# A change to a kernel

A Trainium2 kernel in Tile. Each change is traced through the code before it is run; then its result is given, and at the end why.

## The inputs

From the reference program:

~~~python
D_MODEL = 1024
BATCH = 1
SEQ = 2048
DEPTH = 1
CHUNK = 64
N_LEFT_CHUNKS = 8
HEAD_DIM = 64
D_ATT = 3 * D_MODEL // 8
D_RET = 3 * D_MODEL // 8
D_CONV = D_MODEL - D_ATT - D_RET
D_MIX = D_ATT + D_CONV + D_RET
H_ATT = D_ATT // HEAD_DIM
H_RET = D_RET // HEAD_DIM
CONV_K = 31
REL_CLIP = 128
D_FF = 4 * D_MODEL
D_PLE = 256
ROPE_THETA = 10000.0
EPS = 1e-6
SPLIT_SIZES = [D_ATT, D_ATT, D_ATT, 2 * D_CONV, D_RET, D_RET, D_RET, D_RET]
D_IN = sum(SPLIT_SIZES)
kernel_name = "hymba_style_chunk_causal_hybrid_trunk"
_first_inputs = setup_inputs
_narrow_inputs = setup_inputs
~~~

The reference program's inputs, by name, type and shape:

~~~text
x: float32 [1, 2048, 1024]
p: float32 [1, 1, 2048, 256]
norm_mix_g: float32 [1, 1024]
w_in: float32 [1, 1024, 3200]
qn_g: float32 [1, 64]
kn_g: float32 [1, 64]
rel_bias: float32 [1, 6, 257]
conv_w: float32 [1, 31, 256]
conv_b: float32 [1, 256]
conv_ln_g: float32 [1, 256]
conv_ln_b: float32 [1, 256]
conv_pw_w: float32 [1, 256, 256]
conv_pw_b: float32 [1, 256]
ret_gn_g: float32 [1, 384]
w_o: float32 [1, 1024, 1024]
norm_ffn_g: float32 [1, 1024]
w1: float32 [1, 1024, 4096]
w2: float32 [1, 4096, 1024]
norm_ple_g: float32 [1, 1024]
w_pg: float32 [1, 1024, 1024]
w_ple: float32 [1, 256, 1024]
~~~

## The kernel

This version passes the check below. Parts that the changes do not touch are left out, as marked.

~~~python
import math
from contextlib import ExitStack
import numpy as np
import concourse.bass as bass
import concourse.tile as tile
from concourse import mybir
from concourse.masks import make_identity
from concourse._compat import with_exitstack
F32 = mybir.dt.float32
F32R = mybir.dt.float32r
AF = mybir.ActivationFunctionType
ALU = mybir.AluOpType
AX = mybir.AxisListType
P = 128
D = 1024
S = 2048
T = 512
NB = S // T
NT = T // P
KT = D // P
HD = 64
NH = 6
NPAIR = NH // 2
NTAP = 31
DC = 256
DFF = 4096
EPS = 1e-6
UNIT = 1024
HALF = 512
AHEAD = 1500
LATE = -2000
AT, RT = (2, 4, 6), (3, 5, 7)
@with_exitstack
def trunk(ctx, tc, a, out):
    nc = tc.nc
    V, A, G = nc.vector, nc.scalar, nc.gpsimd
    clk, posn = [0.0], [0.0]
    class PE:
        @staticmethod
        def matmul(o, x, y, start, stop):
            n = y.shape[-1]
            clk[0] += max(n, 256) / 2400.0 if y.dtype == F32R else max(4 * n, 512) / 2400.0
            tc.keep_in_program_order(nc.tensor.matmul(o, x, y, start=start, stop=stop))
        @staticmethod
        def transpose(o, x, i):
            clk[0] += 256 / 2400.0
            tc.keep_in_program_order(nc.tensor.transpose(o, x, i))
    cpool = ctx.enter_context(tc.tile_pool(name="const", bufs=1))
    sp = ctx.enter_context(tc.tile_pool(name="sp", bufs=1))
    ps = ctx.enter_context(tc.tile_pool(name="ps", bufs=1, space=bass.MemoryType.PSUM))
    def ctile(name, shape, src=None, dt=F32):
        t = cpool.tile(shape, dt, tag=name, name=name)
        if src is not None:
            nc.sync.dma_start(t, src)
        return t
    def stile(tag, bufs, shape, name=None, dt=F32):
        return sp.tile(list(shape), dt, tag=tag, name=name or tag, bufs=bufs)
    def rawt(name):
        return stile("raw", 2, [P, UNIT], name)
    def whalf(name):
        return stile("w", 9, [P, 2, HALF], name, F32R)
    def big(name, slot):
        return stile(f"big{slot}", 1, [P, 8, T], name, F32R)
    def anat(name):
        return stile("anat", 4, [P, 512], name)
    def rnat(name):
        return stile("rnat", 4, [P, 512], name)
    def etmp(name):
        return stile("et", 4, [P, 256], name)
    def tmp(name, n):
        return stile("t", 4, [P, n], name)
    def kv(name, shape=(P, 512), dt=F32):
        return stile("kv", 17, shape, name, dt)
    def cv(name, dt=F32, n=T):
        return stile("cv", 5, [P, n], name, dt)
    def accb():
        return ps.tile([P, 512], F32, tag="acc", name="acc", bufs=2)
    def sb2(name):
        return ps.tile([P, 1024], F32, tag="s", name=name, bufs=2)
    def rbank(name):
        return ps.tile([P, 512], F32, tag="r", name=name, bufs=1)
    def pob(name):
        return ps.tile([P, NT, P], F32, tag="po", name=name, bufs=1)
    def f(t):
        return t.bitcast(F32)
    cnt = [0]
    def wunit(src, n=HALF):
        r = []
        with tc.high_priority(offset=AHEAD):
            raw = rawt("raw")
            nc.sync.dma_start(raw[:, : 2 * n], src)
            for c in range(2):
                w = whalf("w")
                x = raw[:, c * n : c * n + n]
                A.activation(w[:, 0, :n], x, AF.Copy)
                cnt[0] += 1
                eng = G if cnt[0] % 2 else V
                eng.tensor_tensor(w[:, 1, :n], x, f(w[:, 0, :n]), ALU.subtract)
                r.append(w)
        return r
    def wnat(srcs, n=HALF):
        ws = [w for s in srcs for w in wunit(s, n)]
        return lambda k: (ws[k][:, 0, :n], ws[k][:, 1, :n])
    def wstat(src):
        ws = wunit(src)
        return lambda k: tuple(ws[k // 4][:, i, (k % 4) * P : (k % 4) * P + P] for i in range(2))
    def mm3(o, x, y, start, stop):
        PE.matmul(o, x[0], y[0], start=start, stop=False)
        PE.matmul(o, x[0], y[1], start=False, stop=False)
        PE.matmul(o, x[1], y[0], start=False, stop=stop)
    def cost(n):
        return 3 * n / 2400.0
    def mm3s(o, x, y, start, stop):
        c = cost(o.shape[-1]) / 3
        PE.matmul(o, x[0], y[0], start=start, stop=False)
        yield c
        PE.matmul(o, x[0], y[1], start=False, stop=False)
        yield c
        PE.matmul(o, x[1], y[0], start=False, stop=stop)
    def gemm(items, nk, lag, lhs, rhs, n, evac):
        items = list(items)
        banks = {}
        for step in range((len(items) - 1) * lag + nk):
            for i, it in enumerate(items):
                k = step - i * lag
                if 0 <= k < nk:
                    if k == 0:
                        banks[i] = accb()
                    yield from mm3s(banks[i][:, :n], lhs(it, k), rhs(it, k), k == 0, k == nk - 1)
                    if k == nk - 1:
                        evac(it, banks.pop(i))
                    yield cost(n) / 3
    def tok(xh, xl, k0=0):
        return lambda t, k: (xh[:, k0 + k, t * P : t * P + P], xl[:, k0 + k, t * P : t * P + P])
    def stationary(w, nk, hi, lo, o):
        for k in range(nk):
            mm3(o, w(k), (hi(k), lo(k)), k == 0, k == nk - 1)
    def rstd(o, var, n):
        G.tensor_tensor(o, var, nhalf[:, :n], ALU.pow)
    def split_tr(b, hi, lo, scale):
        A.activation(hi, b, AF.Copy, scale=scale)
        V.scalar_tensor_tensor(lo, b, scale, f(hi), ALU.mult, ALU.subtract)
    def stat_steps(w, nk, hi, lo, o, n):
        for k in range(nk):
            yield from mm3s(o, w(k), (hi(k), lo(k)), k == 0, k == nk - 1)
            yield cost(n) / 3
    def sumsq(halves, junk, ss, t):
        for j in range(2):
            A.activation(junk[j], halves[j], AF.Square, scale=1.0 / 32.0, accum_out=ss[:, 2 * t + j : 2 * t + j + 1])
    def meansq(ss, c=0, n=NT):
        v = ss[:, : 2 * NT].rearrange("p (t j) -> p t j", j=2)[:, c : c + n]
        o = ss[:, 2 * NT + c : 2 * NT + c + n]
        V.scalar_tensor_tensor(o, v[:, :, 1], EPS, v[:, :, 0], ALU.add, ALU.add)
        return o
    def norm_tr(h, gidx, c, j, hi, lo):
        b = sb2("ntr")
        x = slice(c * 256, c * 256 + 256)
        for k in range(4):
            for i in range(2):
                PE.transpose(b[:, k * 256 + i * P : k * 256 + i * P + P], h[2 * c + i][j][:, k * P : k * P + P], ident)
        for k in range(4):
            g = ng[:, gidx, 4 * j + k : 4 * j + k + 1]
            split_tr(b[:, k * 256 : k * 256 + 256], hi[:, 4 * j + k, x], lo[:, 4 * j + k, x], g)
    def hstats(h, ss, t):
        junk = [tmp("junk", 512) for _ in range(2)]
        A.activation(junk[0], h[t][0], AF.Square, scale=1.0 / 32.0, accum_out=ss[:, 2 * t : 2 * t + 1])
        V.tensor_tensor_reduce(junk[1], h[t][1], h[t][1], 1.0 / D, 0.0, ALU.mult, ALU.add, ss[:, 2 * t + 1 : 2 * t + 2])
    cur = {}
    W = dict(qk=0.5, qs=1.5, st=2.6, ss=0.3, ts=1.3, vo=1.2, oo=1.2, r1=1.6, r2=1.2, r3=1.0, r4=3.0, c1=3.0, c2=1.0, c3=0.6)
    NFH = 3
    def xnorm(blk):
        xh, xl = big("xh", 0), big("xl", 1)
        cur["x"] = xh, xl
        tk = slice(blk * T, blk * T + T)
        ss = stile("xss", 1, [P, 40])
        def stats(t):
            x = [(anat if blk else rnat)("xs") for _ in range(2)]
            with tc.high_priority(offset=AHEAD):
                for j in range(2):
                    nc.sync.dma_start(x[j], a["x"][blk * T + t * P : blk * T + t * P + P, j * 512 : j * 512 + 512])
            sumsq(x, x, ss, t)
        for k in range(KT):
            raw = anat("xraw")
            with tc.high_priority(offset=AHEAD):
                nc.sync.dma_start(raw, a["xT"][k][:, tk])
            split_tr(raw, xh[:, k], xl[:, k], ng[:, 0, k : k + 1])
            yield
        for t in range(NT):
            stats(t)
            yield
        r = ss[:, 12:16]
        rstd(r, meansq(ss), NT)
        rk = ss[:, 16:40].rearrange("p (t n) -> p t n", n=NH)
        V.tensor_tensor(rk, kdec.unsqueeze(1).to_broadcast([P, NT, NH]),
                        r.unsqueeze(2).to_broadcast([P, NT, NH]), ALU.mult)
        cur["r"], cur["rk"] = r, rk
        yield
    def rbcast():
        b = rbank("rb")
        for t in range(NT):
            dg = stile("rk", 1, [P, P], "dg")
            V.tensor_scalar(dg, ident, cur["r"][:, t : t + 1], None, ALU.mult)
            PE.matmul(b[:, t * P : t * P + P], ones, dg, start=True, stop=True)
        R = cv("R")
        A.activation(R, b[:, :T], AF.Copy)
        return R
    def conv_proj(blk):
        xh, xl = cur["x"]
        hi, lo = (lambda k: xh[:, k]), (lambda k: xl[:, k])
        gls = []
        def sigmoid(b):
            sig = tmp("sig", T)
            V.tensor_tensor(sig, b, cur["R"], ALU.mult)
            A.activation(sig, sig, AF.Sigmoid)
            G.tensor_tensor(sig, sig, cur["R"], ALU.mult)
            return sig
        def glu(c, b, sig):
            gl = cv("gl", n=T + NTAP - 1)
            V.tensor_copy(gl[:, : NTAP - 1], hist[:, c])
            V.tensor_tensor(gl[:, NTAP - 1 :], b, sig, ALU.mult)
            V.tensor_copy(hist[:, c], gl[:, T:])
            gls.append(gl)
        if blk == 0:
            ss = [sb2("cvp") for _ in range(2)]
            bs = [s[:, i * 512 : i * 512 + 512] for s in ss for i in range(2)]
            for i in range(4):
                yield from stat_steps(cur["w"][i], KT, hi, lo, bs[i], T)
            cur["R"] = rbcast()
            for c in range(2):
                glu(c, bs[2 * c + 1], sigmoid(bs[2 * c]))
        else:
            for c in range(2):
                b = accb()
                yield from stat_steps(wstat(a["wc"][2 * c]), KT, hi, lo, b, T)
                if c == 0:
                    cur["R"] = rbcast()
                sig = sigmoid(b)
                b = accb()
                yield from stat_steps(wstat(a["wc"][2 * c + 1]), KT, hi, lo, b, T)
                glu(c, b, sig)
        ys = []
        with tc.high_priority(offset=LATE):
            for c in range(2):
                gl = gls[c]
                y = cv("y")
                V.tensor_scalar(y, gl[:, :T], cw[:, c, 0:1], cvec[:, 0, c : c + 1], ALU.mult, ALU.add)
                for j in range(1, NTAP):
                    V.scalar_tensor_tensor(y, gl[:, j : j + T], cw[:, c, j : j + 1], y, ALU.mult, ALU.add)
                ys.append(y)
        cur["ys"] = ys
    def conv_mix(limit):
        ys = cur["ys"]
        mh, ml = mix()
        z = [cv("z") for _ in range(2)]
        for u in range(2):
            b = rbank("cvt")
            b2 = b.rearrange("p (t n) -> p t n", n=DC)
            s6 = stile("s6", 2, [P, 20])
            for i in range(2):
                t = 2 * u + i
                for c in range(2):
                    PE.transpose(b2[:, i, c * P : c * P + P], ys[c][:, t * P : t * P + P], ident)
                V.bn_stats(s6[:, 6 * i : 6 * i + 6], b2[:, i])
                V.bn_aggr(s6[:, 12 + 2 * i : 14 + 2 * i], s6[:, 6 * i : 6 * i + 6])
            mv = s6[:, 12:16].rearrange("p (t c) -> p t c", c=2)
            V.tensor_scalar(s6[:, 16:18], mv[:, :, 1], EPS, None, ALU.add)
            rstd(s6[:, 18:20], s6[:, 16:18], 2)
            for i in range(2):
                V.tensor_scalar(z[u][:, i * DC : i * DC + DC], b2[:, i], s6[:, 12 + 2 * i : 13 + 2 * i],
                                s6[:, 18 + i : 19 + i], ALU.subtract, ALU.mult)
            yield W["c1"]
        pw = wnat([a["pw"]], DC)
        hl = []
        for c in range(2):
            b = rbank("cvb")
            for t in range(NT):
                PE.transpose(b[:, t * P : t * P + P], z[t // 2][:, (t % 2) * DC + c * P : (t % 2) * DC + c * P + P], ident)
            A.activation(ys[c], b, AF.Silu, bias=cvec[:, 2, c : c + 1], scale=cvec[:, 1, c : c + 1])
            yh, yl = cv("yh", F32R), cv("yl", F32R)
            A.activation(yh, ys[c], AF.Copy)
            V.tensor_tensor(yl, ys[c], f(yh), ALU.subtract)
            hl.append((yh, yl))
            yield W["c2"]
        yield W["c3"]
        while posn[0] < limit:
            yield 0.1
        for c in range(2):
            b = rbank("cpw")
            w = lambda k: tuple(x[:, c * P : c * P + P] for x in pw(k))
            for k in range(2):
                for _ in mm3s(b, w(k), hl[k], k == 0, k == 1):
                    yield 0
                yield 0
            bias = cvec[:, 3, c : c + 1]
            A.activation(mh[:, c], b, AF.Identity, bias=bias)
            V.scalar_tensor_tensor(ml[:, c], b, bias, f(mh[:, c]), ALU.add, ALU.subtract)
            yield W["c2"]
    def att_proj(p):
        xh, xl = cur["x"]
        r = cur["r"]
        nats = [None] * NT
        v = kv("v", (P, NT, P))
        cur["an", p], cur["v", p] = nats, v
        def evac(t, b):
            n = anat("an")
            raw, sq = etmp("qk"), etmp("sq")
            rt = r[:, t : t + 1]
            A.activation(raw, b[:, :256], AF.Copy, scale=rt)
            A.activation(v[:, t], b[:, 256:384], AF.Copy, scale=rt)
            A.activation(sq, raw, AF.Square)
            ss = stile("ass", 4, [P, 12])
            V.tensor_reduce(ss[:, 0:4], sq.rearrange("p (g d) -> p g d", d=HD), AX.X, ALU.add)
            V.tensor_scalar(ss[:, 4:8], ss[:, 0:4], 1.0 / HD, EPS, ALU.mult, ALU.add)
            rstd(ss[:, 8:12], ss[:, 4:8], 4)
            G.tensor_tensor(n.rearrange("p (g r d) -> p g r d", r=2, d=HD),
                            raw.rearrange("p (g d) -> p g d", d=HD).unsqueeze(2).to_broadcast([P, 4, 2, HD]),
                            ss[:, 8:12].unsqueeze(2).unsqueeze(3).to_broadcast([P, 4, 2, HD]), ALU.mult)
            nats[t] = n
        rhs = wnat(a["wa"][p], 384)
        yield from gemm(range(NT), KT, 4, tok(xh, xl), lambda t, k: rhs(k), 384, evac)
    def mix():
        if "m" not in cur:
            cur["m"] = big("mh", 2), big("ml", 3)
        return cur["m"]
    def att_mix(p):
        nats, v = cur["an", p], cur["v", p]
# ... lines 327 to 352 left out
        def scores(t, h):
# ... lines 354 to 370 left out
            return s, pt, c0 // P, n // P
        def trans(t, h, s, pt, g0, nch):
            n = nch * P
            for c in range(nch):
# ... lines 375 to 381 left out
        def values(t, h, pT, g0, nch):
            hr = slice(h * HD, h * HD + HD)
            for c in range(nch):
                g = g0 + c
                vv = vprev[:, g] if g < 4 else v[:, g - 4]
                PE.matmul(po[:, t, hr], pT[:, c * P : c * P + P], vv[:, hr], start=(c == 0), stop=(c == nch - 1))
                yield 0
        th = [(t, h) for t in range(NT) for h in range(2)]
        sc, rdy, pv = {}, {}, None
        for i in range(2):
            sc[i] = scores(*th[i])
# ... lines 393 to 410 left out
        mh, ml = mix()
# ... lines 412 to 422 left out
    def ret_proj(blk, p):
        xh, xl = cur["x"]
        r, rk = cur["r"], cur["rk"]
# ... lines 426 to 430 left out
        nats = [None] * NT
        cur["rn", p] = nats
        def evac(t, b):
            n = rnat("rn")
            raw, rb = etmp("rqk"), etmp("rb")
            rt = r[:, t : t + 1]
            A.activation(raw, b[:, :256], AF.Copy, scale=rt)
            for h in range(2):
                x = slice(256 + h * HD, 256 + h * HD + HD)
                A.activation(n[:, x], b[:, x], AF.Copy, scale=rk[:, t, 2 * p + h : 2 * p + h + 1])
            A.activation(n[:, 384:], b[:, 384:], AF.Copy, scale=rt)
            bc = lambda x, m: x.unsqueeze(1).to_broadcast([P, m, 32])
            r4 = raw.rearrange("p (g s d) -> p g s d", s=2, d=32)
            b4 = rb.rearrange("p (g s d) -> p g s d", s=2, d=32)
            V.tensor_tensor(b4[:, :, 0], r4[:, :, 1], bc(cs[:, t, 32:64], 4), ALU.mult)
            V.tensor_tensor(b4[:, :, 1], r4[:, :, 0], bc(cs[:, t, 64:], 4), ALU.mult)
            V.tensor_tensor(n[:, :256].rearrange("p (g d) -> p g d", d=32), raw.rearrange("p (g d) -> p g d", d=32),
                            bc(cs[:, t, :32], 8), ALU.mult)
            G.tensor_tensor(n[:, :256], n[:, :256], rb, ALU.add)
            nats[t] = n
        rhs = wnat(a["wr"][p])
        yield from gemm(range(NT), KT, 4, tok(xh, xl), lambda t, k: rhs(k), 512, evac)
    def ret_mix(p):
        nats = cur["rn", p]
        o = stile("ro", 1, [P, NT, P])
        for t in range(NT):
            A.activation(nats[t][:, 384:], nats[t][:, 384:], AF.Silu)
        for t in range(NT):
            n = nats[t]
            s = rbank("rs")
            for j in range(2):
                PE.transpose(s[:, j * P : j * P + P], n[:, j * P : j * P + P], ident)
            kT = stile("rk", 1, [P, P])
# ... lines 464 to 503 left out
        mh, ml = mix()
# ... lines 505 to 509 left out
    def wo_a(blk):
        mh, ml = mix()
        h = [[None, None] for _ in range(NT)]
        cur["h"] = h
        def evac(it, b):
            t, half = it
            V.tensor_tensor(h[t][half], h[t][half], b, ALU.add)
        for half in range(2):
            rhs = wnat([a["w_o"][half][u] for u in range(3)])
            with tc.high_priority(offset=AHEAD):
                for t in range(NT):
                    h[t][half] = kv("h")
                    nc.sync.dma_start(h[t][half], a["x"][blk * T + t * P : blk * T + t * P + P, half * 512 : half * 512 + 512])
            yield from gemm([(t, half) for t in range(NT)], 6, 3, lambda it, k: tok(mh, ml)(it[0], k),
                            lambda it, k: rhs(k), 512, evac)
    def wo_b():
        mh, ml = mix()
        h = cur["h"]
        def evac(it, b):
            t, half = it
            V.tensor_tensor(h[t][half], h[t][half], b, ALU.add)
        rhs = [wnat([a["w_o"][half][3]]) for half in range(2)]
        yield from gemm([(t, half) for t in range(NT) for half in range(2)], 2, 1,
                        lambda it, k: tok(mh, ml, 6)(it[0], k), lambda it, k: rhs[it[1]](k), 512, evac)
        del cur["m"]
    def norm2():
        h = cur["h"]
        xh, xl = big("xh", 0), big("xl", 1)
        cur["x2"] = xh, xl
        for c in range(2):
            for j in range(2):
                norm_tr(h, 1, c, j, xh, xl)
                yield 0
    def norm2_stats():
        ss = stile("nss", 1, [P, 16])
        cur["r2"] = ss[:, 12:16]
        for t in range(NT):
            hstats(cur["h"], ss, t)
            yield
        V.reciprocal(ss[:, 12:16], meansq(ss))
        yield
    def ffn_act(hid, j, b, x):
        r = tmp("r", T)
        s = tmp("sqr", T)
        A.activation(r[:, x], b, AF.Relu)
        G.tensor_tensor(s[:, x], r[:, x], r[:, x], ALU.mult)
        A.activation(hid[:, j, x], r[:, x], AF.Square)
        V.tensor_tensor(hid[:, 4 + j, x], s[:, x], f(hid[:, j, x]), ALU.subtract)
    def ffn1(g):
        hid = big("hid", 2 + g % 2)
        cur["hid", g] = hid
        js = list(range(4))
        if g == 0:
            ws = [wstat(a["w1"][j]) for j in range(NFH)]
            for c in range(2):
                x = slice(c * 256, c * 256 + 256)
                for j in range(NFH):
                    b = accb()
                    for k in range(KT):
                        xh, xl = cur["x2"]
                        yield from mm3s(b[:, :256], ws[j](k), (xh[:, k, x], xl[:, k, x]), k == 0, k == KT - 1)
                        yield cost(256) / 3
                    ffn_act(hid, j, b[:, :256], x)
            js = js[NFH:]
        xh, xl = cur["x2"]
        for j in js:
            b = accb()
            yield from stat_steps(wstat(a["w1"][4 * g + j]), KT, lambda k: xh[:, k], lambda k: xl[:, k], b, T)
            ffn_act(hid, j, b, slice(0, T))
    def ffn2(g, last):
        h, hid = cur["h"], cur["hid", g]
        lhs = lambda it, k: tuple(hid[:, 4 * i + k, it[0] * P : it[0] * P + P] for i in range(2))
        def evac(it, b):
            t, half = it
            V.scalar_tensor_tensor(h[t][half], b, cur["r2"][:, t : t + 1], h[t][half], ALU.mult, ALU.add)
        src = a["w2"][g]
        if last:
            rhs = [wnat(src[half]) for half in range(2)]
            yield from gemm([(t, half) for t in range(NT) for half in range(2)], 4, 4, lhs,
                            lambda it, k: rhs[it[1]](k), 512, evac)
        else:
            for half in range(2):
                rhs = wnat(src[half])
                yield from gemm([(t, half) for t in range(NT)], 4, 4, lhs, lambda it, k: rhs(k), 512, evac)
    def late(slots):
        h = cur["h"]
        xh, xl = big("xh", slots[0]), big("xl", slots[1])
        cur["x3"] = xh, xl
        ss = stile("nss", 1, [P, 16])
        for c in range(2):
            for j in range(2):
                norm_tr(h, 2, c, j, xh, xl)
                yield
        for t in range(NT):
            hstats(h, ss, t)
            yield
        rstd(ss[:, 12:16], meansq(ss), NT)
        cur["r3"] = ss[:, 12:16]
        yield
    def gate(blk, half):
        xh, xl = cur["x3"]
        h = cur["h"]
        b0 = blk * T
        if half == 0:
            pt = []
            with tc.high_priority(offset=AHEAD):
                for k in range(2):
                    raw = tmp("praw", T)
                    nc.sync.dma_start(raw, a["pT"][k][:, b0 : b0 + T])
                    ph, pl = f(anat("ph")).bitcast(F32R), f(anat("pl")).bitcast(F32R)
                    A.activation(ph, raw, AF.Copy)
                    G.tensor_tensor(pl, raw, f(ph), ALU.subtract)
                    pt.append((ph, pl))
            cur["pt"] = pt
        pt = cur["pt"]
        w = wnat([a["w_ple"][half]])
        emb = []
        for t in range(NT):
            if t % 2 == 0:
                s = sb2("ple")
            o = s[:, (t % 2) * 512 : (t % 2) * 512 + 512]
            x = slice(t * P, t * P + P)
            for k in range(2):
                yield from mm3s(o, (pt[k][0][:, x], pt[k][1][:, x]), w(k), k == 0, k == 1)
                yield cost(512) / 3
            emb.append(o)
        sl = slice(half * 512, half * 512 + 512)
        def evac(t, b):
            gt = tmp("gate", 512)
            A.activation(gt, b, AF.Sigmoid, scale=cur["r3"][:, t : t + 1])
            V.tensor_tensor(gt, gt, emb[t], ALU.mult)
            G.tensor_tensor(h[t][half], h[t][half], gt, ALU.add)
            nc.sync.dma_start(out[b0 + t * P : b0 + t * P + P, sl], h[t][half])
        rhs = wnat(a["w_pg"][half])
        yield from gemm(range(NT), KT, 4, tok(xh, xl), lambda t, k: rhs(k), 512, evac)
    kvc = [(None, None)] * NPAIR
    ng_ = DFF // 512
    segs, start = [], {}
    total = [0.0]
    def seg(name, gen, c):
        start[name] = (total[0], c)
        segs.append(gen)
        total[0] += c
# ... lines 653 to 668 left out
    for half in range(2):
        seg(("gate", NB - 1, half), lambda half=half: gate(NB - 1, half), cP + 8 * cost(512))
    tasks = []
    AS, RS, CS, CE, RE = 0.25, 0.1, 0.3, 0.3, 0.6
    def at(name, frac):
        s, c = start[name]
        return s + frac * c
    def spread(n, t0, t1):
        return [t0 + (t1 - t0) * i / (n - 1) for i in range(n)]
    def place(gen, ts):
        tasks.append([ts, gen, None])
    chains = [[], []]
    def chain(i, gen, start, end):
        chains[i].append([start, end, gen, None, 0.0])
    L = NB - 1
    for b in range(NB):
        if b:
            place(lambda b=b: xnorm(b), spread(13, at(("g2", b - 1, 6), 0.05), at(("g2", b - 1, 7), 0.8)))
            place(lambda: late((2, 3)), spread(9, at(("conv", b), 0.02), at(("conv", b), 0.95)))
        cw_at = ("ap", b, 0) if b else ("rp", b, 0)
        chain(1, lambda e=at(cw_at, 0.75): conv_mix(e), at(cw_at, CS), at(("ap", b, 1), CE))
        for p in range(NPAIR):
            nxt = ("rp", b, p + 1) if p < 2 else ("wob", b)
            chain(0, lambda p=p: att_mix(p), at(("rp", b, p), AS), at(nxt, 0.0))
            chain(1, lambda p=p: ret_mix(p), at(("ap", b, p + 1), RS) if p < 2 else at(("woa", b), RS / 2),
                  at(nxt, RE if p < 2 else 0.0))
        place(norm2, [at(("wob", b), 0.7), at(("wob", b), 0.82), at(("g1", b, 0), 0.005), at(("g1", b, 0), 0.05)])
        place(norm2_stats, spread(5, at(("g1", b, 0), 0.6), at(("g1", b, 1), 0.7)))
    place(lambda: late((0, 1)), [at(("g2", L, 7), x) for x in (0.6, 0.75)]
          + spread(7, at(("gate", L, 0), 0.005), at(("gate", L, 0), 0.12)))
    def advance(pos):
        posn[0] = pos
        for t in list(tasks):
            while t[0] and t[0][0] <= pos:
                t[0].pop(0)
                if t[2] is None:
                    t[2] = t[1]()
                next(t[2], None)
            if not t[0]:
                for _ in t[2]:
                    pass
                tasks.remove(t)
        for c in chains:
            while c and c[0][0] <= pos:
                t = c[0]
                if t[1] > pos and clk[0] < t[4]:
                    break
                if t[3] is None:
                    t[3] = t[2]()
                try:
                    t[4] = clk[0] + next(t[3]) + 0.01
                except StopIteration:
                    c.pop(0)
    with tc.high_priority(offset=AHEAD):
        ng = ctile("ng", [P, 3, KT], a["norm_g"])
        ident = ctile("ident", [P, P])
        make_identity(nc, ident)
        ones = ctile("ones", [P, P])
        G.memset(ones, 1.0)
        nhalf = ctile("nhalf", [P, 4])
        G.memset(nhalf, -0.5)
        kdec = ctile("kdec", [P, NH], a["kdec"])
# ... lines 731 to 737 left out
    for _ in first:
# ... lines 739 to 782 left out
def _layout(i):
# ... lines 784 to 789 left out
    win = i["w_in"][0]
    def units(cols, nu):
        n = cols.shape[1]
        nk = cols.shape[0] // (nu * P)
        return cols.reshape(nu, nk, P, n).transpose(0, 2, 1, 3).reshape(nu, P, nk * n)
    def pair(offs, p):
        return np.concatenate([win[:, f + p * P : f + p * P + P] for f in offs], axis=1)
    o["wa"] = c(np.stack([units(pair((0, 384, 768), p), 4) for p in range(NPAIR)]))
    o["wr"] = c(np.stack([units(pair((1664, 2048, 2432, 2816), p), 4) for p in range(NPAIR)]))
    o["wc"] = c(np.concatenate([units(win[:, f : f + P], 1) for f in (1408, 1152, 1536, 1280)]))
    o["pw"] = c(units(i["conv_pw_w"][0], 1)[0])
    wo = i["w_o"][0].reshape(8, P, D)[[3, 4, 0, 5, 1, 6, 2, 7]].reshape(D, D)
    o["w_o"] = c(np.stack([units(wo[:, f : f + 512], 4) for f in (0, 512)]))
    w1 = i["w1"][0]
    o["w1"] = c(np.concatenate([units(w1[:, f : f + P], 1) for f in range(0, DFF, P)]))
    w2 = i["w2"][0]
    o["w2"] = c(np.stack([np.stack([units(w2[g * 512 : g * 512 + 512, f : f + 512], 2) for f in (0, 512)]) for g in range(8)]))
    o["w_pg"] = c(np.stack([units(i["w_pg"][0][:, f : f + 512], 4) for f in (0, 512)]))
    o["w_ple"] = c(np.concatenate([units(i["w_ple"][0][:, f : f + 512], 1) for f in (0, 512)]))
    q = np.arange(P)[:, None]
    j = np.arange(640)[None, :]
    rel = np.clip(512 + q - j, -128, 128) + 128
    dead = ((q < 64) & (j >= 576)) | ((q >= 64) & (j < 64))
    o["bias"] = c(np.where(dead[None], np.float32(-1e30), i["rel_bias"][0][:, rel]))
    o["qn_g"] = c(np.tile(i["qn_g"][0], 2)[:, None])
    o["kn_g"] = c(np.tile(i["kn_g"][0], 2)[:, None])
# ... lines 816 to 820 left out
def kernel(**inputs):
# ... lines 822 to 825 left out
    for name, arr in _layout({k: np.asarray(v) for k, v in inputs.items()}).items():
        arr = np.ascontiguousarray(arr)
        arrays[f"in_{name}_dram"] = arr
        aps[name] = nc.dram_tensor(f"in_{name}_dram", arr.shape, mybir.dt.from_np(arr.dtype), kind="ExternalInput").ap()
    o = nc.dram_tensor("out_0_dram", (S, D), F32, kind="ExternalOutput").ap()
    with tile.TileContext(nc) as tc:
        trunk(tc, aps, o)
    r = _run(nc, [arrays], core_ids=[0])
    return r.results[0]["out_0_dram"].reshape(1, S, D)
~~~

## The check

Each version is built for the chip and then run in the instruction-level simulator with its race detector on. The run must end, and the outputs must be finite and agree with the reference within bounds. A version can fail by a data race, a semaphore race, a deadlock, NaN or inf, wrong values, a read of memory that it has not written, or a refusal by the build. The simulator fills memory that was never written with NaN and refuses most reads of bytes that still belong to an earlier tile. Tile gives a tile its slot at its first write; tiles of one tag take their slots in the order in which the code first writes them, while other ready work may be reordered; a deadlock over slots is found when the kernel is built.

## Change 1, to the kernel above

~~~diff
--- before.py
+++ after.py
@@ -30,6 +30,7 @@
 AHEAD = 1500
 LATE = -2000
 AT, RT = (2, 4, 6), (3, 5, 7)
+WOA = [(j, k) for ks in ((0, 1, 2, 3), (4, 5)) for j in range(2) for k in ks] + [(j, k) for j in range(2, KT) for k in range(6)]
 @with_exitstack
 def trunk(ctx, tc, a, out):
     nc = tc.nc
@@ -104,12 +105,16 @@
     def wstat(src):
         ws = wunit(src)
         return lambda k: tuple(ws[k // 4][:, i, (k % 4) * P : (k % 4) * P + P] for i in range(2))
-    def mm3(o, x, y, start, stop):
-        PE.matmul(o, x[0], y[0], start=start, stop=False)
-        PE.matmul(o, x[0], y[1], start=False, stop=False)
-        PE.matmul(o, x[1], y[0], start=False, stop=stop)
     def cost(n):
         return 3 * n / 2400.0
+    def stream(units):
+        got = {}
+        def blk(i):
+            if i // 8 not in got:
+                got.clear()
+                got[i // 8] = wunit(units[i // 8])
+            return tuple(got[i // 8][i % 8 // 4][:, s, (i % 4) * P : (i % 4) * P + P] for s in range(2))
+        return blk
     def mm3s(o, x, y, start, stop):
         c = cost(o.shape[-1]) / 3
         PE.matmul(o, x[0], y[0], start=start, stop=False)
@@ -132,9 +137,6 @@
                     yield cost(n) / 3
     def tok(xh, xl, k0=0):
         return lambda t, k: (xh[:, k0 + k, t * P : t * P + P], xl[:, k0 + k, t * P : t * P + P])
-    def stationary(w, nk, hi, lo, o):
-        for k in range(nk):
-            mm3(o, w(k), (hi(k), lo(k)), k == 0, k == nk - 1)
     def rstd(o, var, n):
         G.tensor_tensor(o, var, nhalf[:, :n], ALU.pow)
     def split_tr(b, hi, lo, scale):
@@ -152,22 +154,36 @@
         o = ss[:, 2 * NT + c : 2 * NT + c + n]
         V.scalar_tensor_tensor(o, v[:, :, 1], EPS, v[:, :, 0], ALU.add, ALU.add)
         return o
-    def norm_tr(h, gidx, c, j, hi, lo):
-        b = sb2("ntr")
-        x = slice(c * 256, c * 256 + 256)
-        for k in range(4):
-            for i in range(2):
-                PE.transpose(b[:, k * 256 + i * P : k * 256 + i * P + P], h[2 * c + i][j][:, k * P : k * P + P], ident)
-        for k in range(4):
-            g = ng[:, gidx, 4 * j + k : 4 * j + k + 1]
-            split_tr(b[:, k * 256 : k * 256 + 256], hi[:, 4 * j + k, x], lo[:, 4 * j + k, x], g)
-    def hstats(h, ss, t):
-        junk = [tmp("junk", 512) for _ in range(2)]
-        A.activation(junk[0], h[t][0], AF.Square, scale=1.0 / 32.0, accum_out=ss[:, 2 * t : 2 * t + 1])
-        V.tensor_tensor_reduce(junk[1], h[t][1], h[t][1], 1.0 / D, 0.0, ALU.mult, ALU.add, ss[:, 2 * t + 1 : 2 * t + 2])
+    def rms_split(j, gidx, x, sq):
+        h = cur["h"][j]
+        g = ng[:, gidx, j : j + 1]
+        A.activation(x[0][:, j], h, AF.Copy, scale=g)
+        eng = G if j % 2 else V
+        eng.scalar_tensor_tensor(x[1][:, j], h, g, f(x[0][:, j]), ALU.mult, ALU.subtract)
+        if j == 0:
+            A.activation(sq, h, AF.Square)
+        else:
+            q = tmp("q", T)
+            A.activation(q, h, AF.Square)
+            G.tensor_tensor(sq, sq, q, ALU.add)
+    def rms_rstd(r):
+        b = rbank("ms")
+        sq = cur["sq"]
+        for t in range(NT):
+            PE.matmul(b[:, t : t + 1], sq[:, t * P : t * P + P], ones, start=True, stop=True)
+        v = stile("rms", 2, [P, 2 * NT])
+        V.tensor_scalar(v[:, :NT], b[:, :NT], 1.0 / D, EPS, ALU.mult, ALU.add)
+        rstd(v[:, NT:], v[:, :NT], NT)
+        yield
+        bcast(v[:, NT:], r)
+        yield
+    def bcast(v, r):
+        b = rbank("rb")
+        for t in range(NT):
+            PE.transpose(b[:, t * P : t * P + P], v[:, t : t + 1].to_broadcast([P, P]), ident)
+        A.activation(r, b[:, :T], AF.Copy)
     cur = {}
     W = dict(qk=0.5, qs=1.5, st=2.6, ss=0.3, ts=1.3, vo=1.2, oo=1.2, r1=1.6, r2=1.2, r3=1.0, r4=3.0, c1=3.0, c2=1.0, c3=0.6)
-    NFH = 3
     def xnorm(blk):
         xh, xl = big("xh", 0), big("xl", 1)
         cur["x"] = xh, xl
@@ -195,15 +211,6 @@
                         r.unsqueeze(2).to_broadcast([P, NT, NH]), ALU.mult)
         cur["r"], cur["rk"] = r, rk
         yield
-    def rbcast():
-        b = rbank("rb")
-        for t in range(NT):
-            dg = stile("rk", 1, [P, P], "dg")
-            V.tensor_scalar(dg, ident, cur["r"][:, t : t + 1], None, ALU.mult)
-            PE.matmul(b[:, t * P : t * P + P], ones, dg, start=True, stop=True)
-        R = cv("R")
-        A.activation(R, b[:, :T], AF.Copy)
-        return R
     def conv_proj(blk):
         xh, xl = cur["x"]
         hi, lo = (lambda k: xh[:, k]), (lambda k: xl[:, k])
@@ -224,16 +231,19 @@
             ss = [sb2("cvp") for _ in range(2)]
             bs = [s[:, i * 512 : i * 512 + 512] for s in ss for i in range(2)]
             for i in range(4):
+                if i == 3:
+                    cur["R"] = cv("R")
+                    bcast(cur["r"], cur["R"])
                 yield from stat_steps(cur["w"][i], KT, hi, lo, bs[i], T)
-            cur["R"] = rbcast()
             for c in range(2):
                 glu(c, bs[2 * c + 1], sigmoid(bs[2 * c]))
         else:
             for c in range(2):
+                if c == 0:
+                    cur["R"] = cv("R")
+                    bcast(cur["r"], cur["R"])
                 b = accb()
                 yield from stat_steps(wstat(a["wc"][2 * c]), KT, hi, lo, b, T)
-                if c == 0:
-                    cur["R"] = rbcast()
                 sig = sigmoid(b)
                 b = accb()
                 yield from stat_steps(wstat(a["wc"][2 * c + 1]), KT, hi, lo, b, T)
@@ -248,8 +258,15 @@
                     V.scalar_tensor_tensor(y, gl[:, j : j + T], cw[:, c, j : j + 1], y, ALU.mult, ALU.add)
                 ys.append(y)
         cur["ys"] = ys
-    def conv_mix(limit):
-        ys = cur["ys"]
+    def load_pw():
+        cur["pw"] = pww = ctile("pww", [P, 2, 2 * DC], dt=F32R)
+        raw = tmp("pwraw", 512)
+        nc.sync.dma_start(raw, a["pw"])
+        A.activation(pww[:, 0], raw, AF.Copy)
+        V.tensor_tensor(pww[:, 1], raw, f(pww[:, 0]), ALU.subtract)
+        yield
+    def conv_mix():
+        ys, pww = cur["ys"], cur["pw"]
         mh, ml = mix()
         z = [cv("z") for _ in range(2)]
         for u in range(2):
@@ -260,6 +277,7 @@
                 t = 2 * u + i
                 for c in range(2):
                     PE.transpose(b2[:, i, c * P : c * P + P], ys[c][:, t * P : t * P + P], ident)
+            for i in range(2):
                 V.bn_stats(s6[:, 6 * i : 6 * i + 6], b2[:, i])
                 V.bn_aggr(s6[:, 12 + 2 * i : 14 + 2 * i], s6[:, 6 * i : 6 * i + 6])
             mv = s6[:, 12:16].rearrange("p (t c) -> p t c", c=2)
@@ -269,7 +287,6 @@
                 V.tensor_scalar(z[u][:, i * DC : i * DC + DC], b2[:, i], s6[:, 12 + 2 * i : 13 + 2 * i],
                                 s6[:, 18 + i : 19 + i], ALU.subtract, ALU.mult)
             yield W["c1"]
-        pw = wnat([a["pw"]], DC)
         hl = []
         for c in range(2):
             b = rbank("cvb")
@@ -282,11 +299,9 @@
             hl.append((yh, yl))
             yield W["c2"]
         yield W["c3"]
-        while posn[0] < limit:
-            yield 0.1
         for c in range(2):
             b = rbank("cpw")
-            w = lambda k: tuple(x[:, c * P : c * P + P] for x in pw(k))
+            w = lambda k: tuple(pww[:, i, k * DC + c * P : k * DC + c * P + P] for i in range(2))
             for k in range(2):
                 for _ in mm3s(b, w(k), hl[k], k == 0, k == 1):
                     yield 0
@@ -385,7 +400,7 @@
                 g = g0 + c
                 vv = vprev[:, g] if g < 4 else v[:, g - 4]
                 PE.matmul(po[:, t, hr], pT[:, c * P : c * P + P], vv[:, hr], start=(c == 0), stop=(c == nch - 1))
-                yield 0
+            yield 0
         th = [(t, h) for t in range(NT) for h in range(2)]
         sc, rdy, pv = {}, {}, None
         for i in range(2):
@@ -447,14 +462,17 @@
             V.tensor_tensor(n[:, :256].rearrange("p (g d) -> p g d", d=32), raw.rearrange("p (g d) -> p g d", d=32),
                             bc(cs[:, t, :32], 8), ALU.mult)
             G.tensor_tensor(n[:, :256], n[:, :256], rb, ALU.add)
+            e = etmp("e")[:, :P]
+            A.activation(e, n[:, 384:], AF.Exp, scale=-1.0)
+            V.tensor_scalar(e, e, 1.0, None, ALU.add)
+            V.reciprocal(e, e)
+            G.tensor_tensor(n[:, 384:], n[:, 384:], e, ALU.mult)
             nats[t] = n
         rhs = wnat(a["wr"][p])
         yield from gemm(range(NT), KT, 4, tok(xh, xl), lambda t, k: rhs(k), 512, evac)
     def ret_mix(p):
         nats = cur["rn", p]
         o = stile("ro", 1, [P, NT, P])
-        for t in range(NT):
-            A.activation(nats[t][:, 384:], nats[t][:, 384:], AF.Silu)
         for t in range(NT):
             n = nats[t]
             s = rbank("rs")
@@ -509,139 +527,109 @@
         yield 0
     def wo_a(blk):
         mh, ml = mix()
-        h = [[None, None] for _ in range(NT)]
-        cur["h"] = h
-        def evac(it, b):
-            t, half = it
-            V.tensor_tensor(h[t][half], h[t][half], b, ALU.add)
-        for half in range(2):
-            rhs = wnat([a["w_o"][half][u] for u in range(3)])
-            with tc.high_priority(offset=AHEAD):
-                for t in range(NT):
-                    h[t][half] = kv("h")
-                    nc.sync.dma_start(h[t][half], a["x"][blk * T + t * P : blk * T + t * P + P, half * 512 : half * 512 + 512])
-            yield from gemm([(t, half) for t in range(NT)], 6, 3, lambda it, k: tok(mh, ml)(it[0], k),
-                            lambda it, k: rhs(k), 512, evac)
+        tk = slice(blk * T, blk * T + T)
+        h = cur["h"] = [kv("h") for _ in range(KT)]
+        with tc.high_priority(offset=AHEAD):
+            for j in range(KT):
+                nc.sync.dma_start(h[j], a["xT"][j][:, tk])
+        w = stream(a["w_oa"])
+        banks = {}
+        for i, (j, k) in enumerate(WOA):
+            if k == 0:
+                banks[j] = accb()
+            yield from mm3s(banks[j], w(i), (mh[:, k], ml[:, k]), k == 0, k == 5)
+            if k == 5:
+                V.tensor_tensor(h[j], h[j], banks.pop(j), ALU.add)
+            yield cost(T) / 3
     def wo_b():
         mh, ml = mix()
         h = cur["h"]
-        def evac(it, b):
-            t, half = it
-            V.tensor_tensor(h[t][half], h[t][half], b, ALU.add)
-        rhs = [wnat([a["w_o"][half][3]]) for half in range(2)]
-        yield from gemm([(t, half) for t in range(NT) for half in range(2)], 2, 1,
-                        lambda it, k: tok(mh, ml, 6)(it[0], k), lambda it, k: rhs[it[1]](k), 512, evac)
+        x = cur["x2"] = big("xh", 0), big("xl", 1)
+        sq = cur["sq"] = anat("sq")
+        w = stream(a["w_ob"])
+        for j in range(KT):
+            b = accb()
+            for k in range(2):
+                yield from mm3s(b, w(2 * j + k), (mh[:, 6 + k], ml[:, 6 + k]), k == 0, k == 1)
+                if k == 1:
+                    V.tensor_tensor(h[j], h[j], b, ALU.add)
+                    rms_split(j, 1, x, sq)
+                yield cost(T) / 3
         del cur["m"]
     def norm2():
-        h = cur["h"]
-        xh, xl = big("xh", 0), big("xl", 1)
-        cur["x2"] = xh, xl
-        for c in range(2):
-            for j in range(2):
-                norm_tr(h, 1, c, j, xh, xl)
-                yield 0
-    def norm2_stats():
-        ss = stile("nss", 1, [P, 16])
-        cur["r2"] = ss[:, 12:16]
-        for t in range(NT):
-            hstats(cur["h"], ss, t)
-            yield
-        V.reciprocal(ss[:, 12:16], meansq(ss))
-        yield
-    def ffn_act(hid, j, b, x):
-        r = tmp("r", T)
-        s = tmp("sqr", T)
-        A.activation(r[:, x], b, AF.Relu)
-        G.tensor_tensor(s[:, x], r[:, x], r[:, x], ALU.mult)
-        A.activation(hid[:, j, x], r[:, x], AF.Square)
-        V.tensor_tensor(hid[:, 4 + j, x], s[:, x], f(hid[:, j, x]), ALU.subtract)
+        cur["r2"] = cv("r2")
+        yield from rms_rstd(cur["r2"])
     def ffn1(g):
-        hid = big("hid", 2 + g % 2)
-        cur["hid", g] = hid
-        js = list(range(4))
-        if g == 0:
-            ws = [wstat(a["w1"][j]) for j in range(NFH)]
-            for c in range(2):
-                x = slice(c * 256, c * 256 + 256)
-                for j in range(NFH):
-                    b = accb()
-                    for k in range(KT):
-                        xh, xl = cur["x2"]
-                        yield from mm3s(b[:, :256], ws[j](k), (xh[:, k, x], xl[:, k, x]), k == 0, k == KT - 1)
-                        yield cost(256) / 3
-                    ffn_act(hid, j, b[:, :256], x)
-            js = js[NFH:]
+        hid = cur["hid", g] = big("hid", 2 + g % 2)
         xh, xl = cur["x2"]
-        for j in js:
+        for j in range(4):
             b = accb()
             yield from stat_steps(wstat(a["w1"][4 * g + j]), KT, lambda k: xh[:, k], lambda k: xl[:, k], b, T)
-            ffn_act(hid, j, b, slice(0, T))
+            r = tmp("r", T)
+            s = tmp("s", T)
+            V.scalar_tensor_tensor(r, b, 0.0, cur["r2"], ALU.max, ALU.mult)
+            G.tensor_tensor(s, r, r, ALU.mult)
+            A.activation(hid[:, j], r, AF.Square)
+            V.tensor_tensor(hid[:, 4 + j], s, f(hid[:, j]), ALU.subtract)
     def ffn2(g, last):
         h, hid = cur["h"], cur["hid", g]
-        lhs = lambda it, k: tuple(hid[:, 4 * i + k, it[0] * P : it[0] * P + P] for i in range(2))
-        def evac(it, b):
-            t, half = it
-            V.scalar_tensor_tensor(h[t][half], b, cur["r2"][:, t : t + 1], h[t][half], ALU.mult, ALU.add)
-        src = a["w2"][g]
         if last:
-            rhs = [wnat(src[half]) for half in range(2)]
-            yield from gemm([(t, half) for t in range(NT) for half in range(2)], 4, 4, lhs,
-                            lambda it, k: rhs[it[1]](k), 512, evac)
-        else:
-            for half in range(2):
-                rhs = wnat(src[half])
-                yield from gemm([(t, half) for t in range(NT)], 4, 4, lhs, lambda it, k: rhs(k), 512, evac)
-    def late(slots):
-        h = cur["h"]
-        xh, xl = big("xh", slots[0]), big("xl", slots[1])
-        cur["x3"] = xh, xl
-        ss = stile("nss", 1, [P, 16])
-        for c in range(2):
-            for j in range(2):
-                norm_tr(h, 2, c, j, xh, xl)
-                yield
-        for t in range(NT):
-            hstats(h, ss, t)
+            x = cur["x3"] = big("xh", 0), big("xl", 1)
+            sq = cur["sq"] = cv("sq")
+        w = stream(a["w2"][g])
+        for j in range(KT):
+            b = accb()
+            for k in range(4):
+                yield from mm3s(b, w(4 * j + k), (hid[:, k], hid[:, 4 + k]), k == 0, k == 3)
+                if k == 3:
+                    V.tensor_tensor(h[j], h[j], b, ALU.add)
+                    if last:
+                        rms_split(j, 2, x, sq)
+                yield cost(T) / 3
+    def late():
+        x = cur["x3"] = big("xh", 2), big("xl", 3)
+        sq = cur["sq"] = anat("sq")
+        for j in range(KT):
+            rms_split(j, 2, x, sq)
             yield
-        rstd(ss[:, 12:16], meansq(ss), NT)
-        cur["r3"] = ss[:, 12:16]
-        yield
+    def late_rstd():
+        cur["r3"] = stile("ro", 1, [P, T], "r3")
+        yield from rms_rstd(cur["r3"])
     def gate(blk, half):
         xh, xl = cur["x3"]
         h = cur["h"]
-        b0 = blk * T
+        tk = slice(blk * T, blk * T + T)
         if half == 0:
-            pt = []
+            pt = cur["pt"] = []
             with tc.high_priority(offset=AHEAD):
                 for k in range(2):
                     raw = tmp("praw", T)
-                    nc.sync.dma_start(raw, a["pT"][k][:, b0 : b0 + T])
+                    nc.sync.dma_start(raw, a["pT"][k][:, tk])
                     ph, pl = f(anat("ph")).bitcast(F32R), f(anat("pl")).bitcast(F32R)
                     A.activation(ph, raw, AF.Copy)
                     G.tensor_tensor(pl, raw, f(ph), ALU.subtract)
                     pt.append((ph, pl))
-            cur["pt"] = pt
         pt = cur["pt"]
-        w = wnat([a["w_ple"][half]])
-        emb = []
-        for t in range(NT):
-            if t % 2 == 0:
+        w = stream(a["w_g"][half])
+        for i in range(4):
+            j = 4 * half + i
+            if i % 2 == 0:
                 s = sb2("ple")
-            o = s[:, (t % 2) * 512 : (t % 2) * 512 + 512]
-            x = slice(t * P, t * P + P)
+            e = s[:, i % 2 * T : i % 2 * T + T]
             for k in range(2):
-                yield from mm3s(o, (pt[k][0][:, x], pt[k][1][:, x]), w(k), k == 0, k == 1)
-                yield cost(512) / 3
-            emb.append(o)
-        sl = slice(half * 512, half * 512 + 512)
-        def evac(t, b):
-            gt = tmp("gate", 512)
-            A.activation(gt, b, AF.Sigmoid, scale=cur["r3"][:, t : t + 1])
-            V.tensor_tensor(gt, gt, emb[t], ALU.mult)
-            G.tensor_tensor(h[t][half], h[t][half], gt, ALU.add)
-            nc.sync.dma_start(out[b0 + t * P : b0 + t * P + P, sl], h[t][half])
-        rhs = wnat(a["w_pg"][half])
-        yield from gemm(range(NT), KT, 4, tok(xh, xl), lambda t, k: rhs(k), 512, evac)
+                yield from mm3s(e, w(10 * i + k), pt[k], k == 0, k == 1)
+                yield cost(T) / 3
+            b = accb()
+            for k in range(KT):
+                yield from mm3s(b, w(10 * i + 2 + k), (xh[:, k], xl[:, k]), k == 0, k == KT - 1)
+                if k == KT - 1:
+                    gt = tmp("gate", T)
+                    V.tensor_tensor(gt, b, cur["r3"], ALU.mult)
+                    A.activation(gt, gt, AF.Sigmoid)
+                    V.tensor_tensor(gt, gt, e, ALU.mult)
+                    G.tensor_tensor(h[j], h[j], gt, ALU.add)
+                    nc.sync.dma_start(out[j * P : j * P + P, tk], h[j])
+                yield cost(T) / 3
     kvc = [(None, None)] * NPAIR
     ng_ = DFF // 512
     segs, start = [], {}
@@ -669,7 +657,7 @@
     for half in range(2):
         seg(("gate", NB - 1, half), lambda half=half: gate(NB - 1, half), cP + 8 * cost(512))
     tasks = []
-    AS, RS, CS, CE, RE = 0.25, 0.1, 0.3, 0.3, 0.6
+    AS, RS, RT0, CS, CE, RE, LE, NE, NF = 0.25, 0.1, 0.03, 0.4, 0.3, 0.95, 0.5, 0.12, 0.22
     def at(name, frac):
         s, c = start[name]
         return s + frac * c
@@ -681,21 +669,23 @@
     def chain(i, gen, start, end):
         chains[i].append([start, end, gen, None, 0.0])
     L = NB - 1
+    place(load_pw, [at(("ap", 0, 0), 0.5)])
     for b in range(NB):
         if b:
             place(lambda b=b: xnorm(b), spread(13, at(("g2", b - 1, 6), 0.05), at(("g2", b - 1, 7), 0.8)))
-            place(lambda: late((2, 3)), spread(9, at(("conv", b), 0.02), at(("conv", b), 0.95)))
-        cw_at = ("ap", b, 0) if b else ("rp", b, 0)
-        chain(1, lambda e=at(cw_at, 0.75): conv_mix(e), at(cw_at, CS), at(("ap", b, 1), CE))
+            place(late, spread(8, at(("conv", b), 0.01), at(("conv", b), LE)))
+            place(late_rstd, [at(("conv", b), 0.75), at(("conv", b), 0.9)])
+        if b:
+            chain(1, conv_mix, at(("ap", b, 0), CS), at(("ap", b, 1), CE))
         for p in range(NPAIR):
             nxt = ("rp", b, p + 1) if p < 2 else ("wob", b)
             chain(0, lambda p=p: att_mix(p), at(("rp", b, p), AS), at(nxt, 0.0))
-            chain(1, lambda p=p: ret_mix(p), at(("ap", b, p + 1), RS) if p < 2 else at(("woa", b), RS / 2),
+            chain(1, lambda p=p: ret_mix(p), at(("ap", b, p + 1), RS) if p < 2 else at(("woa", b), RT0),
                   at(nxt, RE if p < 2 else 0.0))
-        place(norm2, [at(("wob", b), 0.7), at(("wob", b), 0.82), at(("g1", b, 0), 0.005), at(("g1", b, 0), 0.05)])
-        place(norm2_stats, spread(5, at(("g1", b, 0), 0.6), at(("g1", b, 1), 0.7)))
-    place(lambda: late((0, 1)), [at(("g2", L, 7), x) for x in (0.6, 0.75)]
-          + spread(7, at(("gate", L, 0), 0.005), at(("gate", L, 0), 0.12)))
+            if b == 0 and p == 0:
+                chain(1, conv_mix, at(("ap", b, 1), 0.5), at(("rp", b, 2), 0.5))
+        place(norm2, [at(("g1", b, 0), NE), at(("g1", b, 0), NF)])
+    place(late_rstd, [at(("gate", L, 0), NE), at(("gate", L, 0), NF)])
     def advance(pos):
         posn[0] = pos
         for t in list(tasks):
@@ -716,14 +706,15 @@
                 if t[3] is None:
                     t[3] = t[2]()
                 try:
-                    t[4] = clk[0] + next(t[3]) + 0.01
+                    d = next(t[3])
+                    t[4] = clk[0] + d + 0.01
                 except StopIteration:
                     c.pop(0)
     with tc.high_priority(offset=AHEAD):
         ng = ctile("ng", [P, 3, KT], a["norm_g"])
         ident = ctile("ident", [P, P])
         make_identity(nc, ident)
-        ones = ctile("ones", [P, P])
+        ones = ctile("ones", [P, 1])
         G.memset(ones, 1.0)
         nhalf = ctile("nhalf", [P, 4])
         G.memset(nhalf, -0.5)
@@ -799,13 +790,17 @@
     o["wc"] = c(np.concatenate([units(win[:, f : f + P], 1) for f in (1408, 1152, 1536, 1280)]))
     o["pw"] = c(units(i["conv_pw_w"][0], 1)[0])
     wo = i["w_o"][0].reshape(8, P, D)[[3, 4, 0, 5, 1, 6, 2, 7]].reshape(D, D)
-    o["w_o"] = c(np.stack([units(wo[:, f : f + 512], 4) for f in (0, 512)]))
+    def blocks(w, order):
+        b = [w[k * P : k * P + P, j * P : j * P + P] for j, k in order]
+        return np.concatenate(b, axis=1).reshape(P, -1, 8 * P).transpose(1, 0, 2)
+    o["w_oa"] = c(blocks(wo, WOA))
+    o["w_ob"] = c(blocks(wo, [(j, k) for j in range(KT) for k in (6, 7)]))
     w1 = i["w1"][0]
     o["w1"] = c(np.concatenate([units(w1[:, f : f + P], 1) for f in range(0, DFF, P)]))
     w2 = i["w2"][0]
-    o["w2"] = c(np.stack([np.stack([units(w2[g * 512 : g * 512 + 512, f : f + 512], 2) for f in (0, 512)]) for g in range(8)]))
-    o["w_pg"] = c(np.stack([units(i["w_pg"][0][:, f : f + 512], 4) for f in (0, 512)]))
-    o["w_ple"] = c(np.concatenate([units(i["w_ple"][0][:, f : f + 512], 1) for f in (0, 512)]))
+    o["w2"] = c(np.stack([blocks(w2, [(j, 4 * g + k) for j in range(KT) for k in range(4)]) for g in range(8)]))
+    wg = np.concatenate([i["w_ple"][0], i["w_pg"][0]], axis=0)
+    o["w_g"] = c(np.stack([blocks(wg, [(4 * f + j, k) for j in range(4) for k in range(10)]) for f in range(2)]))
     q = np.arange(P)[:, None]
     j = np.arange(640)[None, :]
     rel = np.clip(512 + q - j, -128, 128) + 128
@@ -827,8 +822,8 @@
         arr = np.ascontiguousarray(arr)
         arrays[f"in_{name}_dram"] = arr
         aps[name] = nc.dram_tensor(f"in_{name}_dram", arr.shape, mybir.dt.from_np(arr.dtype), kind="ExternalInput").ap()
-    o = nc.dram_tensor("out_0_dram", (S, D), F32, kind="ExternalOutput").ap()
+    o = nc.dram_tensor("out_0_dram", (D, S), F32, kind="ExternalOutput").ap()
     with tile.TileContext(nc) as tc:
         trunk(tc, aps, o)
     r = _run(nc, [arrays], core_ids=[0])
-    return r.results[0]["out_0_dram"].reshape(1, S, D)
+    return np.ascontiguousarray(r.results[0]["out_0_dram"].T).reshape(1, S, D)
~~~

### Trace

1. Hunks in order.
 - `WOA`: 48 (j, k) pairs.
 - `mm3` and `stationary` go; `stream` takes tag `w`.
 - `norm_tr` and `hstats` are replaced by `rms_split`, `rms_rstd` and `bcast` (tags `t`, `r`, `rms`).
 - `rbcast` becomes `bcast`, issued earlier in `conv_proj`.
 - `load_pw` adds constant `pww`; `conv_mix` loses its limit and its weight load.
 - `values` yields once per call; SiLU moves into `ret_proj`'s evac as exp, add, reciprocal, multiply.
 - `wo_a`, `wo_b`, the ffn and the gate become feature-major; `r2` and the last `sq` use `cv`, other `sq` tiles use `anat`, `r3` uses `ro`.
 - Schedule fractions change, `ones` shrinks to [P, 1], weights are relaid, and the output is (D, S) and transposed on the host.

2. Weight order. `blocks` concatenates 128-column blocks, reshapes to (P, -1, 1024) and transposes to (n/8, P, 1024). `stream.blk(i)` takes unit i//8, tile (i%8)//4, column (i%4)*128, so i=0 is unit 0 column 0, i=13 is unit 1 tile 1 column 128, and i=47 is unit 5 tile 1 column 384. `w_oa` has 6 units, `w_ob` 2, `w2[g]` 4 and `w_g[half]` 5. In the gate, `w(10 * i + k)` with k 0..1 meets the 256 `w_ple` rows and `2 + k` the `w_pg` rows. Each index matches its writer.

3. Does `WOA` need more than two accumulators? The order is (0,0..3), (1,0..3), (0,4),(0,5), (1,4),(1,5), then j=2. Bank 0 is evacuated at (0,5) and bank 1 at (1,5), both before `accb()` for j=2. Tag `acc` has two buffers. Each bank holds one group, so no second start clears an open one.

4. Orientation. The stationary block is [K rows, 128 features] and the moving operand is `mh[:, k]` [K, 512 tokens], so the result is features j by tokens. `h[j]` loads `a["xT"][j][:, tk]` in the same orientation. The store `out[j * P : ..., tk]` fits (D, S), and the host transposes it.

5. Norm arithmetic. `rms_split` sums squares over eight feature tiles. The matmul with `ones` [P,1] gives [128 tokens, 1] per t in columns 0..3 of one bank. Each has start=True, but each is complete at once, so clearing the bits loses no data. Then 1/D, EPS and pow -0.5 follow. `bcast` transposes v[:, t] broadcast to [P,P]: out[i, q] = v[q], the per-token factor on every partition. Formerly `r2` was 1/ms, applied after w2; now relu(b)*rsqrt(ms) is squared, giving the same factor 1/ms inside `hid`. The values agree.

6. Is `r2` written before `ffn1(0)` reads it? `norm2` runs at 0.12 and 0.22 of g1; j=0 ends at 8 of 32 k steps, 0.25. The gate's first evac is after 10 of 40 steps, also 0.25, and the visible cost `cP + 8 * cost(512)` fits 40 units; `late_rstd` broadcasts at 0.22, about step 9. Both broadcasts are traced before their first reader. For b > 0, `late_rstd` at conv 0.75 and 0.9 takes the place of the old `late`, which also ended inside that segment.

7. Operands. `V.scalar_tensor_tensor(r, b, 0.0, cur["r2"], ...)` has one PSUM tensor. `gt*e` has one. The G forms in `rms_split` read `h`, `g` and `x[0]`, all SBUF. `x[1]` is an F32R tile written directly. The Trainium skill on the GPSIMD engine forbids PSUM there; it does not forbid this operation. No new GPSIMD instruction names a PSUM tile.

8. Slots of `anat` and `cv`. `sq` in `wo_b` is first written after att_mix(2) has been forced to its end at wob 0.0, and its last read is at g1 0.12. In `late`, `sq` ends at conv 0.75, before the gate's four ph/pl tiles. In block L it is a `cv` tile, so the four `anat` tiles of the final gate do not meet it. `cv` then holds r2 and sq. In conv it holds R, gl0, gl1, y0, y1: five of five. In `conv_mix`, yl0 waits for z0, whose last readers are the c=1 transposes; those need only the r bank freed by the first Silu, so no cycle.

9. `big` slots. `x2` takes 0 and 1 from the first `wo_b` step; `x` was last read by rp 2. `late` writes 2 and 3 after g2 7. In `ffn2(last)`, `x3` takes 0 and 1. If `last` were true in blocks before L, xnorm(b+1), started at g2 6, would hold those slots. The segment lines giving `last` are left out; no guess is made. The final tasks place no `late` for L, consistent with `last` marking that block only.

10. `kv`: eight h tiles now appear together at the start of woa instead of four and four. The old second half also had all eight live before wob, beside att_mix(2). The att_mix lines are partly left out. Whether the eight h tiles fit the 17 slots beside the k, v and q tiles depends on those unseen lines.

11. ret_mix(0) may end at rp1 0.95, while evac t=0 of ret_proj(1) comes at 11/32 = 0.34 and needs nats[0]'s slot. The chain moves with `clk`: from ap1 0.1 to that evac is about 13.8 + 7.0 = 20.8 us, against 6.8 us per t if r1 to r4 are paid once per t. So nats[0] should be released long before. For b=0, conv_mix (2*1.0*2 + 3.0*2 + 0.6 = 10.6 us) sits between; ret_mix(1) then starts near 0.22 of ap2 and finishes t=0 near 10 us, with the evac at about 22 us. t=3 is needed at 1.0 and forced at 0.95. The internals of ret_mix are left out; the margins are ample on the printed constants.

12. SiLU: x/(1+exp(-x)) is right, and `et` takes three of four slots per evac. Overflow needs x below -88, unlikely after normalisation. `values` still issues every matmul; its group now has no yield inside it. `ones` as [P,1] suits its only printed reader. `pww` is written at ap(0,0) 0.5, before conv_mix at ap(0,1) 0.5 or later. `R` needs `cur["r"]`, set by xnorm before.

13. `r3` in `ro`: gates must precede the first mh writes of the block, since x3 lies in slots 2 and 3, so r3 is finished before ret_mix(0) at ap1. The r bank uses of `late_rstd` fall in conv and g1, when chain 1 is idle.

14. Space: `pww` adds 4096 bytes, `ones` gives back 480. The total cannot be formed because of left-out constants.

15. Weighing: no printed line fails. The riskiest new access is `x3` in big slots 0 and 1 inside `ffn2`, then the later ret_mix deadline; either would show as a deadlock. The read of `r2` at 0.25 is closed by `place(norm2, ...)` at 0.22. A pass is expected.

Verdict before the run: it passes the check (chance of passing: 79 in 100).

### Result

The version was refused by the build.

~~~text
ValueError: I-2704: Engine Pool is invalid for TensorScalarPtr instruction. Must be DVE. A scalar_tensor_tensor runs only on the Vector engine (DVE), and the compiler refuses the program. Use nc.vector.scalar_tensor_tensor
  line 827, in kernel: trunk(tc, aps, o)
  line 750, in trunk: for c in gen():
  line 556, in wo_b: rms_split(j, 1, x, sq)
  line 162, in rms_split: eng.scalar_tensor_tensor(x[1][:, j], h, g, f(x[0][:, j]), ALU.mult, ALU.subtract)
~~~

## Trying a fix

The build refuses a `scalar_tensor_tensor` on Pool: I-2704 says that this instruction runs only on the Vector engine. The change's new line `eng = G if j % 2 else V` in `rms_split` sends it there. `wo_b` calls `rms_split(j, 1, x, sq)` for each feature tile: j=0 takes V and builds, and j=1 is the first to take G, at line 162. Step 7 examined these forms only for PSUM operands. `late` and `ffn2` with `last` go through the same helper and would fail at their odd tiles. A repair must form `h * g - hi` on a permitted engine. Issuing the one fused instruction on V for every j needs no scratch tile and cures all three callers; splitting it into Pool instructions would add an intermediate. The remaining printed `scalar_tensor_tensor` calls use V.

~~~diff
--- before.py
+++ after.py
@@ -159,6 +159,5 @@
         g = ng[:, gidx, j : j + 1]
         A.activation(x[0][:, j], h, AF.Copy, scale=g)
-        eng = G if j % 2 else V
-        eng.scalar_tensor_tensor(x[1][:, j], h, g, f(x[0][:, j]), ALU.mult, ALU.subtract)
+        V.scalar_tensor_tensor(x[1][:, j], h, g, f(x[0][:, j]), ALU.mult, ALU.subtract)
         if j == 0:
             A.activation(sq, h, AF.Square)
~~~

Even tiles already used this form on V, so the odd ones should build, with equal arithmetic and no new tile or byte. The remaining risk lies in what the early refusal hid: `late`, the last `ffn2`, the gate, and slot scheduling, above all the eight `h` tiles of tag `kv` beside att_mix(2), whose lines are partly left out. The printed slot counts fit, so a pass is more likely than not. Chance of passing: 73 in 100.

The patched version passed the check.

The run confirms that the fused form on V for every j is accepted, and that the later code the refusal had hidden passes too; the patched version was not run on a chip. The patch cures the fault for the check and adds no ordering of its own. It gives up the change's alternation of this subtraction between G and V. No other printed line needs the same repair.

## Why change 1 failed

An instruction must exist on the engine that is to issue it, whatever memory its operands lie in. That a `scalar_tensor_tensor` belongs to the Vector engine alone comes from the build's message. Before the change the split into high and low parts was safe: `split_tr` issued it through `V`, and the alternating `eng` in `wunit` carried a `tensor_tensor`.

On a chip. The build refuses this version, so no program exists and nothing reaches a chip.

The trace in hindsight. Step 7 went wrong. It took up "The G forms in `rms_split`", checked only that their operands are in SBUF, and closed on the absence of a prohibition. Whether the opcode exists on that engine was assumed. The printed code gave a warning: every earlier `scalar_tensor_tensor` is issued through `V`, in `split_tr`, `meansq`, the convolution taps, `conv_mix` and the old `ffn2`, while the printed calls on `G` are `tensor_tensor` and `memset`. That makes the opcode on G new here, though only a known engine rule makes it a certain refusal.

Step 13 has a slip that does not bear on the result: the last `late_rstd` is placed in the gate of block L, and the r bank uses in g1 are those of `norm2`. Step 15 says that no printed line fails, but the printed `eng.scalar_tensor_tensor` line does. It also ranked `x3` in slots 0 and 1 and the `ret_mix` deadline as the main risks, to show as a deadlock; the patched version keeps both and passes.

To carry over. When a change sends an instruction to another engine, directly or through an `eng` variable that alternates, check that this opcode is allowed on that engine as well as that its operands are reachable; for `scalar_tensor_tensor` the message allows only the Vector engine.
